# A change to a kernel

A Trainium2 kernel in raw Bass. Each change is traced through the code before it is run; then its result is given, and at the end why.

## The inputs

From the reference program:

~~~python
D_MODEL = 1024
BATCH = 1
SEQ = 512
DEPTH = 2
N_MEM = 256
N_MIXERS = 2
N_A = (DEPTH + 1) // 2
N_B = DEPTH // 2
MIX_WIDTH = D_MODEL
MEM_HEADS = 4
MEM_HEAD_DIM = MIX_WIDTH // 4 // MEM_HEADS
MEM_WIDTH = MEM_HEADS * MEM_HEAD_DIM
MIXER_WIDTH = MIX_WIDTH - MEM_WIDTH
GLA_HEADS = 4
GLA_DV = MIXER_WIDTH // GLA_HEADS
GLA_DK = GLA_DV // 2
GLA_HK = GLA_HEADS * GLA_DK
GLA_GATE_RANK = 16
GLA_GATE_TAU = 16.0
GLA_CHUNK = 64
GLA_IN = 2 * GLA_HK + MIXER_WIDTH + GLA_GATE_RANK + MEM_WIDTH + MIX_WIDTH
DIL_GROUPS = ((128, 1), (512, 4), (2048, 16))
DIL_HEADS = 6
DIL_HEAD_DIM = MIXER_WIDTH // DIL_HEADS
DIL_IN = len(DIL_GROUPS) * 3 * MIXER_WIDTH + MEM_WIDTH + MIX_WIDTH
ROPE_THETA = 500000.0
ROPE_DIM = DIL_HEAD_DIM // 4
NORM_EPS = 1e-6
GRID_W = 64
CTX_LEN = 256
MIX_WIDTH_2 = D_MODEL
NA_HEADS = 6
NA_HEAD_DIM = 64
NA_WIDTH = NA_HEADS * NA_HEAD_DIM
NA_WIN_H = 8
NA_WIN_W = 16
NA_QBLOCK = 16
NA_STRIP = NA_QBLOCK + NA_WIN_W
DIFF_HEADS = 4
DIFF_QK_DIM = 48
def setup_inputs(seed=0):
    out = dict(first_inputs(seed))
    for name, value in second_inputs(seed + 1).items():
        if name != "x":
            out[name + "_2"] = value
    return out
def setup_inputs(seed=0):
    import zlib
    import numpy as np
    out = dict(_drawn_inputs(seed))
    spreads = {}
    factors = {'mem_norm_w': 8.0,
     'norm_w': 2.84,
     'b_gate': 2.716,
     'gla_norm_w': 5.555,
     'na_rpb_2': 8.0,
     'diff_lk2_2': 8.0,
     'conv_b_2': 6.689,
     'conv_ln_b_2': 8.0}
    for name, (base, spread) in spreads.items():
        noise = np.random.default_rng([zlib.crc32(name.encode()), seed]).standard_normal(out[name].shape)
        drawn = base * np.exp(spread * noise) if base else spread * noise
        out[name] = __import__('jax').numpy.asarray(drawn.astype(out[name].dtype))
    for name, factor in factors.items():
        out[name] = (out[name] * factor).astype(out[name].dtype)
    return out
~~~

## The kernel

This version passes the check below. Parts that the changes do not touch are left out, as marked.

~~~python
from contextlib import ExitStack
import itertools
import math
import numpy as np
import concourse.bass as bass
from concourse import mybir
ALU = mybir.AluOpType
ACT = mybir.ActivationFunctionType
F32 = mybir.dt.float32
I32 = mybir.dt.int32
F32R = mybir.dt.float32r
AX_X = mybir.AxisListType.X
AX_XY = mybir.AxisListType.XY
P = 128
D = 1024
KT = D // P
T = 512
TT = T // P
NMEM = 256
CT = NMEM // P
EPS = 1e-6
BANK = 512
BANKS = 8
WCOLS = 512
WSLOTS = 3
WNARROW = 384
MODC = 384
MODS = 3 * D // MODC
GROUP = 32
GROUPS = P // GROUP
UNITS = 4
B_UNITS = 6
HT_BANKS = 5
DEPTH = 3
MH, MD = 4, 64
GH, GK, GV = 4, 96, 192
GCHUNK = 64
GRANK = 16
GTAU = 16.0
BH, BD = 6, 128
BG = 3
DIL = 4
NH, ND = 6, 64
GRID_W, GRID_H = 64, 8
NQB = 4
STRIP = 32
DH, DD, DV = 4, 48, 96
DPAD = 64
CW = 256
CF = CW // P
TAPS = 31
HALO = TAPS // 2
ROW = T + NMEM + 3 * HALO
KEYS = T + NMEM
NEG = -1e30
C_NK, C_NV, C_DK, C_DV, C_NQ, C_NG, C_DQ, C_DG, C_CA, C_CB, C_CG = (
    0, 384, 768, 1152, 1536, 1920, 2304, 2688, 3072, 3328, 3584)
A_Q, A_K, A_V, A_G, A_M, A_GATE = 0, 384, 768, 1536, 1552, 1808
V_C, V_MEM, V_NORM, V_GPRE, V_GPOST, V_GLA, V_SUB, V_CB, V_LG, V_LB = 0, 16, 24, 40, 56, 72, 75, 81, 85, 89
V_BM = 93
V_EARLY = V_GLA
V_ROWS = V_BM + 2 * 3 * D // P
CW_ROWS = 2 * TAPS
STRIP_START = (0, 8, 24, 32)
BIAS_KIND = (0, 1, 1, 2)
BIAS_OFF = (0, -8, -16)
RPB = NH * 15 * 31
RPB_PAD = 16
# ... lines 69 to 81 left out
    half = BD // 4 // 2
# ... lines 83 to 98 left out
    for kind, block in enumerate((0, 1, 3)):
# ... lines 100 to 105 left out
def schedule():
    s = []
    add = lambda readers, *key: s.append((key, readers))
# ... lines 109 to 129 left out
    add("va", "AA", 1)
    add("v", "Aproj", 3)
    for i in (0, 1):
        add("a", "gate", "A", i)
    add("aa", "Ao", 0)
    add("vvvv", "AdS", 1)
    add("va", "AA", 2)
    add("a", "gate", "A", 2)
    add("aa", "Ao", 1)
    add("vvvv", "AdS", 2)
    add("va", "AA", 3)
    add("a", "gate", "A", 3)
    add("aa", "Ao", 2)
    add("vvvv", "AdS", 3)
    add("a", "gate", "A", 4)
    add("aa", "Ao", 3)
    add("a", "gate", "A", 5)
    add("v" * 6, "AoT")
# ... lines 148 to 163 left out
    def modulation():
        n = next(chunk_no)
        if n:
            l, j = divmod(n - 1, MODS)
            add("v", "modC", l, j)
            if j == MODS - 1:
                add("", "modT", l)
        if n < 2 * MODS:
            add("v", "mod", *divmod(n, MODS))
# ... lines 173 to 250 left out
        def turn(slot):
            for n in (2 * slot - 2, 2 * slot - 1):
                if 0 <= n < len(turns):
                    add("a", "dX", l, *turns[n])
            for n in (2 * slot, 2 * slot + 1):
                if n < len(turns):
                    what, t = turns[n]
                    add("v" if t < TT else "a", "dP", l, what, t)
# ... lines 259 to 268 left out
        half = lambda g: add("", "dFp", l, "v", g)
# ... lines 270 to 275 left out
        def beside(n):
            if n == 0:
                add(*values[1])
                turn(5)
                add("vv", "dv", l, 0)
            elif n == 1:
                half(2)
                add("vv", "dv", l, 1)
                turn(6)
            elif n == 3:
                add(*values[2])
# ... lines 287 to 292 left out
    for key, readers in s:
# ... lines 294 to 316 left out
def out_tiles(key):
    return {("wout", "A"): range(TT), ("wout", "B"): range(TT - 1), ("woutl", "B"): (TT - 1,)}[key]
def out_jobs(key):
    tiles = out_tiles(key)
    return [(t, n) for pair in (tiles[0:2], tiles[2:3], tiles[3:4]) for n in range(2) for t in pair]
def split_jobs(key):
    if key[0] in ("nkc", "nq", "nvF", "Bproj"):
        return 3
    return {"gate": 1, "dF": 1, "cv": 2, "qm": 2, "Aqk": 1}.get(key[0], 0)
def split_banks(key, n):
    if key[0] == "cv":
        return [(0, 0), (1, 0), (0, 1), (1, 1)][:n]
    groups = split_jobs(key)
    if key[0] == "gatec":
        return [(0, 1)]
    if key[0] == "nkc":
        return [(g, 1) for g in range(n)]
    if key[0] in ("nq", "nvF", "gate", "dF") and n == 2 * groups:
        return [(g, c) for g in range(groups) for c in range(2)]
    return [(g, 0) for g in range(groups)]
def neighbour_units():
    return [(n, j) for n in range(NQB) for j in range(NH // 2)]
def neighbourhood(add, l):
    units = neighbour_units()
    gates = [step for i in range(KT) for step in ((("a", "gate", "C0", i), ("a", "gatec", "C0", i)) if l == 0 else
                                                  (("", "gatep", "C1", i), ("a", "gate", "C1", i)))]
    def filled(n):
        for _ in range(n):
            step = gates.pop(0)
            add(*step)
            if step[1:] == ("gate", f"C{l}", NH // 2 - 1):
                add("", "gS", l, 0)
    def product(u):
        n, j = units[u]
        add("v" * (j == NH // 2 - 1), "nPV", l, n, j)
    def softmax(u):
        if u < len(units):
            add("", "nM", l, *units[u])
            add("", "nE", l, *units[u])
    filled(2 - l)
    for u in range(DEPTH):
        add("aa", "nS", l, *units[u])
        if u < 2:
            softmax(u)
        if u < 2 or l:
            filled(1)
    add("", "nW", l, *units[0])
    for u, unit in enumerate(units):
        if l == 0 and u:
            product(u - 1)
        add("av", "nT", l, *unit)
        if u + 1 < len(units):
# ... lines 369 to 377 left out
    assert not gates
def turn_banks(key):
    if key[0] == "cvZ":
        return range(BANKS - 1)
    if key[2] == "k" or key[3] >= TT:
        return range(BANKS - 1)
    slot = (6 + key[3] + CT * (key[1] == 0)) // 2 + (key[0] == "dX")
    return (range(BANKS - 1), (4, 5, 6), (4, 6))[max(slot, 4) - 4]
def diff_tiles(l):
    return ([TT + t for t in range(CT)] if l == 0 else []) + list(range(TT))
def diff_items(l):
    return [(t, h) for t in diff_tiles(l) for h in range(DH)]
def diff_stage(add, l, beside):
    tiles, items = diff_tiles(l), diff_items(l)
    todo = []
    def projected(u):
        todo.extend((u, half, piece) for half in range(2) for piece in range(2))
    def project():
        u, half, piece = todo.pop(0)
        add("a" if piece else "", "yo", l, u, half, piece)
    for n in range(len(items) + 2):
        if n >= 2:
            t, h = items[n - 2]
            i = tiles.index(t)
            if h == 0 and i:
                projected(tiles[i - 1])
# ... lines 404 to 411 left out
                add("", "oN", l, tiles[i - 1])
# ... lines 413 to 415 left out
                add("", "nx", tiles[i - 2])
            if todo:
                project()
            if h == 0 and i:
                add("v", "doT", l, tiles[i - 1])
            add("v" if h == DH - 1 else "", "dPV", l, t, h)
        if n == len(items) and l == 0:
            add("vvvv", "hcT", 1)
    before, last = tiles[-2:]
    for half in range(2):
        add("", "yo", l, last, half, 0)
    add("", "oN", l, last)
    add("v", "doT", l, last)
    add("", "yx", l, before)
    add("a", "yo", l, last, 0, 1)
    if l == 0:
        add("", "nx", before)
    add("a", "yo", l, last, 1, 1)
    assert not todo
    add("", "yx", l, last)
    if l == 0:
        add("", "nx", last)
        add("vvv", "nkc", 1)
def fixed_banks(key, i):
    kind = key[0]
    if kind == "dS":
        return (2 * i, 2 * i + 1) if key[2] < TT else (2 * i,)
    if kind == "dT":
        return (4, 5) if key[2] < TT else (4,)
    if kind == "dPV":
        return (6,)
    if kind == "dF" and key[2] == "v":
        return (5,) if i else (7,)
    if kind == "dv":
        return (5,) if i == 0 else (7,) if key[2] == 2 else (6,)
    if kind == "doT":
        return (4,)
    if kind == "yo":
        return (5,) if key[2:4] == (TT - 1, 1) else (7,)
    if kind in ("hcT", "nkc", "nk"):
        return (i,)
    if kind == "hT" and key[1][0] == "C":
        return (3 + i % HT_BANKS,)
    if kind in ("nS", "nT"):
        u = neighbour_units().index(key[2:])
        return (2 * (u % DEPTH) + i,)
    if kind == "nPV":
        return (6,)
    return None
def hybrid_stack_kernel(nc, ins, consts, out):
    steps = schedule()
    base, readers, order_of = {}, [], {}
    for n, (key, who) in enumerate(steps):
        base[key] = len(readers)
        order_of[key] = n
        readers += list(who)
    njobs = {key: len(who) for key, who in steps}
    ordinal, seen = [0] * len(readers), {"a": 0, "v": 0}
    for key, _ in steps:
        emptied = ("nS", *key[1:]) if key[0] == "nE" else key
        if key[0] != "nS":
            for n in range(base[emptied], base[emptied] + njobs[emptied]):
                seen[readers[n]] += 1
                ordinal[n] = seen[readers[n]]
    held, earlier, last_job = [], [], [-1 - i for i in reversed(range(BANKS))]
    for key, who in steps:
        for i in range(len(who)):
            free_ = (7,) if key[0] in ("gate", "gatec") and key[1][0] == "C" else turn_banks(key) if key[0] in ("dP", "dX", "cvZ") else range(BANKS)
            at_ = fixed_banks(key, i) or (min(free_, key=lambda b: last_job[b]),)
            earlier.append(sorted({last_job[b] for b in at_ if last_job[b] >= 0}))
            for b in at_:
                last_job[b] = len(held)
            held.append(at_)
    mem_scale = MD ** -0.5
# ... lines 490 to 492 left out
    with ExitStack() as ctx:
        def sb(name, shape, dt=F32):
            return ctx.enter_context(nc.sbuf_tensor(name, shape, dt))
        def sem(name):
            return ctx.enter_context(nc.semaphore(name))
        def dram(name, shape):
            return nc.dram_tensor(name, shape, F32, kind="Internal").ap()
        arena_cols = 29696
        with (nc.sbuf_tensor("arena", [P, arena_cols], F32) as arena, nc.sbuf_tensor("hT", [P, KT, T], F32) as hT,
              nc.sbuf_tensor("wring", [P, WSLOTS, KT * WCOLS], F32) as wring,
              nc.sbuf_tensor("branch", [P, KT, T], F32) as branch):
# ... lines 504 to 508 left out
        def at(off, *dims, parts=P):
            n = math.prod(dims)
            v = arena[0:parts, off:off + n]
            if len(dims) == 1:
                return v
            names = "abcde"[:len(dims)]
            sizes = {c: d for c, d in zip(names[1:], dims[1:])}
            return v.rearrange(f"p ({' '.join(names)}) -> p {' '.join(names)}", **sizes)
# ... lines 517 to 519 left out
        dil_mask = sb("dil_mask", [P, 3 * P])
# ... lines 521 to 527 left out
        def stats(*dims):
            n = math.prod(dims)
            v = stat[:, cols[0]:cols[0] + n]
            cols[0] += n
            if len(dims) == 1:
                return v
            names = "abcde"[:len(dims)]
            sizes = {c: d for c, d in zip(names[1:], dims[1:])}
            return v.rearrange(f"p ({' '.join(names)}) -> p {' '.join(names)}", **sizes)
# ... lines 537 to 605 left out
        dswap = dil_mask[:, :].rearrange("p (h d) -> p h d", d=DD)
# ... lines 607 to 619 left out
        def dprob(n, half, width):
            l, i = divmod(n, len(diff_items(0)))
            early = ({0: (3072, 3328), 1: (3584, 3840), 2: (0, 256), 3: (3072, 3328)},
                     {0: (0, 768), 1: (3072, 24576), 2: (12288, 26112), 3: (0, 768)})[l]
            if i in early:
                return at(early[i][half], width)
            if i % 3 == 2:
                return at(18688 + half * KEYS, width)
            off = i % 3 * 2 * KEYS + half * KEYS
            return hflat[:, off:off + width]
        dwT = at(20480, 2, TT + CT, P)
        otok = at(22016, 2, DH * DV)
        czn = [at(28664, TT, CW), at(26112, CT, CW)]
        csilu = [at(27008, CF, T), at(28032, CF, NMEM)]
        gmul = at(27008, 2, D)
        ytmp = hflat[:, 3072:4096]
# ... lines 636 to 647 left out
        psum = ctx.enter_context(nc.psum_tensor("psum", [P, BANKS, BANK], F32))
        psum_full = sem("psum_full")
# ... lines 650 to 670 left out
        fw_in, xc_in, x_final, x_saved, x_back, pads_zero, lam_in, lam_dots, lam_exps, lam_ready = (sem(n) for n in (
            "fw_in", "xc_in", "x_final", "x_saved", "x_back", "pads_zero", "lam_in", "lam_dots", "lam_exps",
            "lam_ready"))
        rpb_saved, ebias_saved, bias_ready = (sem(n) for n in ("rpb_saved", "ebias_saved", "bias_ready"))
        bias_in = [sem(f"bias_in{j}") for j in range(NH // 2)]
        nv_saved, strips_in, na_negmax, na_probs, ctx_negmax, ctx_probs = (sem(n) for n in (
            "nv_saved", "strips_in", "na_negmax", "na_probs", "ctx_negmax", "ctx_probs"))
        sub_scaled, gates_ready = sem("sub_scaled"), sem("gates_ready")
        diff_staged, diff_negmax, diff_w, o_sq, o_rstd, o_normed = (sem(n) for n in (
            "diff_staged", "diff_negmax", "diff_w", "o_sq", "o_rstd", "o_normed"))
        conv_done, ln_var, ln_rstd, ln_done = (sem(n) for n in ("conv_done", "ln_var", "ln_rstd", "ln_done"))
        gmul_in, y_gated, y_rstd, x_new, out_saved = (sem(n) for n in ("gmul_in", "y_gated", "y_rstd", "x_new", "out_saved"))
        def bank(key, i):
            return psum[:, held[base[key] + i][0]]
        def claim(pe, key, i):
            for n in earlier[base[key] + i]:
                pe.wait_ge(evac[readers[n]], ordinal[n])
            return bank(key, i)
        def full(eng, key, i):
            eng.wait_ge(psum_full, base[key] + i + 1)
            return bank(key, i)
        def read_by_pe(eng, key):
            eng.wait_ge(psum_full, base[key] + njobs[key])
        def evacuated(eng, key, i=-1):
            n = base[key] + i % njobs[key]
            eng.wait_ge(evac[readers[n]], ordinal[n])
        def cols_of(w, c0, n):
            return w.rearrange("(k p) c -> p k c", p=P)[:, :, c0:c0 + n]
# ... lines 699 to 736 left out
        def chunk(pe, name):
            n = chunk_at[name]
            pe.wait_ge(w_full[n % WSLOTS], loaded(n))
            return slot(n)
        def loads(n):
            return 3 if chunks[n][0][0] == "Bproj" else 1
        def slot(n):
            c = chunks[n][2]
            return wring[:, n % WSLOTS, 0:KT * c].rearrange("p (k c) -> p k c", c=c)
        def loaded(n):
            return 16 * sum(loads(m) for m in range(n % WSLOTS, n + 1, WSLOTS))
        def slot4(n):
            return wring[:, n % WSLOTS, 0:KT * 384].rearrange("p (k s c) -> p k s c", s=3, c=BD)
        def gate_chunk(ph, i):
            if ph == "A":
                return ("gate", ph, i // 3), (i % 3) * P
            if ph == "B":
                n = (i >= 3) + (i >= 5)
                return ("gate", ph, n), (i - (0, 3, 5)[n]) * P
            return (f"g{i // 3}", int(ph[1])), (i % 3) * P
# ... lines 757 to 779 left out
        def head_split(n):
            return n >= split_at[("gate", "A", 0), 0]
        def lo_count(n):
            return sum(head_split(m) == head_split(n) for m in range(n + 1))
        def split_room(n):
            u = split_place(n) - WSLOTS
            if n < split_bounds[0]:
                return (28672, 10240, 11264)[u]
            if n < before_mem:
                return (26112, 17408, 18432)[u]
            if n < split_bounds[1]:
                return (4096, 5120, 13312)[u]
            if n < split_bounds[2]:
                return (24576, 6144, 7168)[u]
            return 6144 + KT * P * u
# ... lines 795 to 799 left out
        def av_parts(i):
            at_ = chunk_at["Av", min(i, 1)]
            c, k = chunks[at_][2], ((0, KT), (0, KT - 1), (KT - 1, KT))[i]
            rest = wring_r[:, at_ % WSLOTS, 0:KT * c].rearrange("p (k c) -> p k c", c=c)
            return at_, slot(at_)[:, k[0]:k[1]], av_hi[i], rest[:, k[0]:k[1]]
        def av_pair(half, k):
            i = 0 if half == 0 else 1 + k // (KT - 1)
            j = k - (KT - 1) * (i == 2)
            _, _, hi, rest = av_parts(i)
            return hi[:, j], rest[:, j]
# ... lines 810 to 813 left out
        def wide_parts(name, l, n, q):
            at_ = chunk_at[name, l, n]
            room = wide_room[name, l][4 * n + q]
            part = lambda ring: ring[:, at_ % WSLOTS, 2 * q * WCOLS:(2 * q + 2) * WCOLS]
            return at_, part(wring), arena_r[:, room:room + 2 * WCOLS], part(wring_r)
        def wide_hi_count(name, l, n, q):
            return wide_list.index((name, l, n, q)) + 1
        def out_count(name, l, st, k):
            return out_list.index((name, l, st, k)) + 1
        def last_use(n):
            key, g = split_list[n]
            if key[0] == "nkc":
                return base["nk", key[1]] + njobs["nk", key[1]]
            if key[0] == "gate" and key[1] == "C0":
                return base["gatec", "C0", key[2]] + 1
            last = max(i for i, (group, _) in enumerate(split_banks(key, njobs[key])) if group == g)
            return base[key] + last + 1
# ... lines 831 to 879 left out
        def hi_at(key, k):
            return KT * hi_keys.index(key) + k + 1
# ... lines 882 to 893 left out
        d_w, d_rec = stats(4, 1), stats(2, 2, DH)
        o_ss, o_rs = stats(TT + CT, DH), stats(TT + CT, DH)
        ln_st, ln_mv, ln_rs = stats(6), stats(3, 2, 2), stats(3, 2)
        y_ss, y_rs = stats(2, 2), stats(2, 2)
# ... lines 898 to 915 left out
        def stage_at(key):
            return stages.index(key)
        def stage_key(n):
            return ("dX", *stages[n][1:])
        def roped_at(key):
            return roped.index(key)
        all_diff = [(l, t, h) for l in range(2) for t, h in diff_items(l)]
        def diff_at(l, t, h):
            return all_diff.index((l, t, h))
        def diff_step(kind, n):
            return (kind, *all_diff[n])
        def diff_tile(l, t):
            return l * (TT + CT) + diff_tiles(l).index(t)
        def o_order(l, t):
            return diff_tile(l, t) + 1
        def halves(t, half):
            if t < TT:
                return psum[:, 2 * half:2 * half + 2, 0:KEYS // 2]
            return psum[:, 2 * half, 0:NMEM]
        def yo_at(l, t):
            return t - TT if t >= TT else CT + t if l == 0 else TT + CT + t
        def ln_pair(l, i):
            return 3 * l + i
        def bprob_tile(g, n):
            if g == 0:
                return bprob[:, P:2 * P] if n == 0 else bprob[:, 2 * n * P:(2 * n + 2) * P]
            return bprob[:, (4 + 4 * g + n) * P:(5 + 4 * g + n) * P]
        def dil_tile(g, n):
            if g == 0:
                return 3 + n // 2, (n % 2) * 2 * P, P if n == 0 else 0
            return 4 + g, n * P, P * g
        def gates_silu(l, part, st):
            return 3 * l + 1 + part + st
        def strips_free(eng, l, n, j):
            if neighbour_units().index((n, j)) < len(nprobT[l]):
                eng.wait_ge(nv_saved, 16 * (l + 1))
        def unit_no(l, n, j):
            return l * len(neighbour_units()) + neighbour_units().index((n, j))
        def bias_no(l, n, j):
            return (l * 3 + BIAS_KIND[n]) * (NH // 2) + j + 1
        def self_bias(pool, l, kind, j):
            if (l, kind) == (0, 0):
                pool.wait_ge(const_in, 48)
            pool.wait_ge(bias_in[j], 16 * GRID_H * (3 * l + kind + 1))
            v = bias[:, j]
            nc.gpsimd.tensor_tensor(v, v, na_mask[:, kind].unsqueeze(1).to_broadcast([P, 2, GRID_H * STRIP]),
                                    ALU.add).then_inc(bias_ready, 1)
        PT_BANKS = ((0, 4), (4, 3), (7, 4), (11, 4))
        PT_TILES = (1, 2, 3, 4, 5, 6, 7, 8, 9, 10, 11, 12, 13, 14, 15)
        DS_BANK = {0: (0, 0), 1: (1, 0), 2: (0, 1), 3: (1, 1), 4: (3, 0), 5: (2, 0), 6: (3, 1)}
        DS_LAST = (2, 3, 5, 6)
        VECS_IN = 16 * 7
        VECS2_IN = 16 * 21
        X_SAVED = (16, 16 * (1 + TT))
        def mod_key(n):
            return ("mod", *divmod(n, MODS))
# ... lines 972 to 1008 left out
        def _(sp):
            def late_vectors():
                n_vec = 0
                def piece(r, c, src):
                    sp.dma_start(vrows2[r - V_EARLY:r - V_EARLY + src.shape[0], c:c + src.shape[1]], src).then_inc(vecs2_in, 16)
                    return 1
# ... lines 1015 to 1039 left out
                sp.dma_start(greset, consts["gla_reset"]).then_inc(gla_in, 16)
                sp.dma_start(dil_mask[:, :], consts["dil_mask"]).then_inc(const_in, 16)
                sp.dma_start(na_mask[:, :, :], consts["na_mask"]).then_inc(const_in, 16)
                sp.dma_start(diff_rope[:, :, :, :], consts["diff_rope"]).then_inc(const_in, 16)
            for t in range(CT):
                sp.dma_start(memraw[:, t], ins["mem"][0, t * P:(t + 1) * P]).then_inc(mem_in[t], 16)
            for _, what, arg in sync_items():
# ... lines 1047 to 1128 left out
                elif what == "gmul":
# ... lines 1130 to 1135 left out
                    for c in range(2):
                        sp.dma_start(gmul[:, c], gate_dram[l, c].partition_broadcast(P)).then_inc(gmul_in, 16)
            for t in range(TT):
                sp.wait_ge(x_new, TT + CT + t + 1)
                sp.dma_start(out[0].rearrange("(t p) d -> p t d", p=P)[:, t], x[:, t]).then_inc(out_saved, 16)
            sp.wait_ge(out_saved, 16 * TT)
        @block.gpsimd
        def _(pool):
            count = {"chain": 0}
            def chained(ins):
                count["chain"] += 1
                ins.then_inc(pool_chain, 1)
                pool.wait_ge(pool_chain, count["chain"])
            def root(rs, ss, n, done):
                chained(nc.gpsimd.tensor_scalar(rs, ss, 1.0 / n, EPS, ALU.mult, ALU.add))
                width = rs.shape[1]
                nc.gpsimd.tensor_tensor(rs, rs, minus_half[:, 0:width], ALU.pow).then_inc(done, 1)
            def norm_roots(ph, t):
                _, _, _, ss, rs = norms[ph]
                pool.wait_ge(sq_done, norm_no[ph, t])
                root(rs[:, t:t + 1], ss[:, t:t + 1], D, rstd_ready)
# ... lines 1157 to 1172 left out
            for key, _ in steps:
# ... lines 1174 to 1243 left out
                elif kind == "dPV":
                    l, t, h = key[1:]
                    if h == DH - 1:
                        pool.wait_ge(o_sq, o_order(l, t))
                        root(o_rs[:, t, :], o_ss[:, t, :], DV, o_rstd)
                elif kind == "cvT":
# ... lines 1250 to 1254 left out
                        chained(nc.gpsimd.tensor_scalar(rs, ln_mv[:, i, :, 1], 1.0, EPS, ALU.mult, ALU.add))
                        nc.gpsimd.tensor_tensor(rs, rs, minus_half[:, 0:2], ALU.pow).then_inc(ln_rstd, 1)
                elif kind == "yo" and key[3:] == (1, 1):
                    l, t = key[1:3]
                    n = yo_at(l, t)
                    b = n % 2
                    evacuated(pool, key)
                    if n >= 2:
                        pool.wait_ge(x_new, n - 1)
                    chained(nc.gpsimd.tensor_tensor(y_rs[:, b, 0:1], y_ss[:, b, 0:1], y_ss[:, b, 1:2], ALU.add))
                    root(y_rs[:, b, 1:2], y_rs[:, b, 0:1], D, y_rstd)
                elif kind == "yx" and key[1] == 0:
                    t = key[2]
                    if t < TT:
                        pool.wait_ge(x_new, yo_at(0, t) + 1)
                        pool.dma_start(x_dram[1, t * P:(t + 1) * P], x[:, t]).then_inc(x_saved, 16)
                    norm_roots("C1" if t < TT else "c1", t % TT)
        @block.scalar
        def _(act):
            count = {"chain": 0}
            def chained(ins):
                count["chain"] += 1
                ins.then_inc(act_chain, 1)
                act.wait_ge(act_chain, count["chain"])
            def free(ins):
                ins.then_inc(evac["a"], 1)
            def move(out, in_, scale=1.0):
                return nc.scalar.activation(out, in_, ACT.Copy, scale=scale)
            def square(ph, t):
                src, dst, _, ss, _ = norms[ph]
                if ph == "c1":
                    dst = cxn1
                nc.scalar.activation(dst[:, t], src[:, t], ACT.Square, accum_out=ss[:, t:t + 1]).then_inc(sq_done, 1)
            def squares_b(key):
                for t in out_tiles(key):
                    evacuated(act, key, out_jobs(key).index((t, 1)))
                    square("F", t)
                    if t != TT - 2:
                        act.wait_ge(x_final, t + 1)
                        square("C0", t)
            def rows(r, src, n):
                act.dma_start(vrows[r:r + n, :], src).then_inc(vecs_in, 16)
            act.dma_start(ident[:, :], consts["ident"]).then_inc(vecs_in, 16)
# ... lines 1298 to 1303 left out
            for key, _ in steps:
# ... lines 1305 to 1336 left out
                elif kind == "outs":
# ... lines 1338 to 1341 left out
                    else:
                        read_by_pe(act, ("gate", "B", 7))
                        act.wait_ge(mem_gated, 2)
                        act.wait_ge(dil_out, max(k for k in rows if k < BH) + 1)
                    for k in rows:
                        move(out_parts[st][0][:, k], out_rows[st][:, k]).then_inc(out_hi, 1)
# ... lines 1348 to 1363 left out
                elif kind in ("hT", "hcT"):
                    l, c, dst, n = (int(key[1][1]), 0, hT_hi, T) if kind == "hT" else (key[1], 1, hcT_hi, NMEM)
                    for k in range(KT):
                        b = full(act, key, k * n // T)
                        lo = (k * n) % T
                        nc.scalar.activation(dst[:, k], b[:, lo:lo + n], ACT.Identity, bias=modv[:, l, 1, k, c:c + 1],
                                             scale=modv[:, l, 0, k, c:c + 1]).then_inc(hi_ready, 1)
                elif kind == "Av":
                    for i in range(0, 8, 2):
# ... lines 1373 to 1582 left out
                elif kind == "dS":
# ... lines 1584 to 1588 left out
                    for half in range(2):
                        src = halves(t, half)
                        dst = dprob(n, half, width)
                        if t < TT:
                            dst = dst.rearrange("p (b k) -> p b k", b=2)
                        act.wait_ge(diff_negmax, 2 * n + half + 1)
                        free(nc.scalar.activation(dst, src, ACT.Exp, bias=d_neg[:, n % 4, half:half + 1], scale=diff_scale,
                                                  accum_out=d_s[:, n % 4, half:half + 1]))
                elif kind == "dT":
                    l, t, h = key[1:]
                    n = diff_at(l, t, h)
                    full(act, key, 0)
                    if t < TT:
                        free(move(dwT[:, n % 2].rearrange("p (b k) q -> p b (k q)", b=2), psum[:, 4:6, 0:3 * P]))
                    else:
                        free(move(dwT[:, n % 2, TT:].rearrange("p k q -> p (k q)"), psum[:, 4, 0:CT * P]))
                elif kind == "cvZ":
                    l = key[1]
                    for i in range(njobs[key]):
                        st, f = divmod(i, CF)
                        n, c = (T, NMEM)[st], 2 * l + f
                        free(nc.scalar.activation(csilu[st][:, f], full(act, key, i)[:, 0:n], ACT.Silu,
                                                  bias=vec[:, V_LB + c:V_LB + c + 1], scale=vec[:, V_LG + c:V_LG + c + 1]))
                elif kind == "yo" and key[4]:
                    l, t, half = key[1:4]
                    n = yo_at(l, t)
                    if n >= 2:
                        act.wait_ge(y_rstd, n - 1)
                    b = bank(key, 0)
                    act.wait_ge(y_gated, 2 * n + half + 1)
                    junk = cxn1[:, t % TT if l == 0 else 0]
                    free(nc.scalar.activation(junk[:, half * BANK:(half + 1) * BANK], b, ACT.Square,
                                              accum_out=y_ss[:, n % 2, half:half + 1]))
                elif kind == "yx" and key[1] == 0:
                    t = key[2]
                    act.wait_ge(x_new, yo_at(0, t) + 1)
                    square("C1" if t < TT else "c1", t % TT)
                if key in mod_after:
                    n = mod_after[key]
# ... lines 1628 to 1633 left out
        def _(dve):
            count = {"chain": 0}
            taps = [0, 0]
            def chained(ins_):
                count["chain"] += 1
                ins_.then_inc(dve_chain, 1)
                dve.wait_ge(dve_chain, count["chain"])
            def free(ins_):
                return ins_.then_inc(evac["v"], 1)
            def mul(out, a, b):
                return nc.vector.tensor_tensor(out, a, b, ALU.mult)
            def scaled(out, a, s):
                return nc.vector.tensor_scalar(out, a, s, None, ALU.mult)
            def norm_scale(ph, t):
                src, dst, _, _, rs = norms[ph]
                dve.wait_ge(rstd_ready, norm_no[ph, t])
                scaled(dst[:, t], src[:, t], rs[:, t:t + 1]).then_inc(xn_ready, 1)
            def final_norm(t):
                dve.wait_ge(rstd_ready, norm_no["F", t])
                nc.vector.scalar_tensor_tensor(x[:, t], x[:, t], norms["F"][4][:, t:t + 1], fw,
                                               ALU.mult, ALU.mult).then_inc(x_final, 1)
                norm_scale("C0", t)
# ... lines 1656 to 1674 left out
            def diff_combine(n):
                l, t, h = all_diff[n]
                evacuated(dve, ("dS", l, t, h))
                rec, s, w = d_rec[:, diff_tile(l, t) % 2, :, h], d_s[:, n % 4], d_w[:, n % 4]
                chained(nc.vector.reciprocal(rec, s))
                chained(nc.vector.scalar_tensor_tensor(w, s[:, 0:1], lam[:, l:l + 1], rec[:, 1:2], ALU.mult, ALU.mult))
                width = KEYS if t < TT else NMEM
                p1, p2 = dprob(n, 0, width), dprob(n, 1, width)
                nc.vector.scalar_tensor_tensor(p1, p2, w, p1, ALU.mult, ALU.add).then_inc(diff_w, 1)
            for key, _ in steps:
                kind = key[0]
# ... lines 1686 to 1723 left out
                elif kind == "modT":
# ... lines 1725 to 1731 left out
                    nc.vector.tensor_copy(modv[:, l, 1], b[:, 0])
                    mul(gatev.rearrange("p c k -> p k c"), b[:, 2], per_feature(V_GPOST)).then_inc(gate_row, 1)
                elif kind == "memT":
                    for i in (1, 3):
# ... lines 1736 to 1853 left out
                    def mem_normalise(i):
                        evacuated(dve, key, i)
                        chained(nc.vector.reciprocal(m_rec[:, ph, i], m_sum[:, ph, i]))
                        mul(mprob[:, i], mprob[:, i],
                            m_rec[:, ph, i].unsqueeze(2).to_broadcast([P, 2, NMEM])).then_inc(mem_probs, 1)
# ... lines 1859 to 1984 left out
                elif kind == "BPV":
# ... lines 1986 to 1991 left out
                    evacuated(dve, ("gate", "B", h))
                    mul(branch[:, h], branch[:, h], bsum).then_inc(dil_out, 1)
                elif kind == "subs":
                    l, i = key[1:]
# ... lines 1996 to 2032 left out
                elif kind == "dP":
                    l, what, t = key[1:]
                    if t < TT:
# ... lines 2036 to 2049 left out
                        evacuated(dve, key)
                        nc.vector.tensor_tensor(st, st, dswap, ALU.add).then_inc(diff_staged, 1)
                        dve.wait_ge(diff_staged, roped_at(key) + 1)
                elif kind == "dv":
                    for i, tiles in enumerate((range(TT, TT + CT), range(TT))):
# ... lines 2055 to 2099 left out
                elif kind == "cW":
# ... lines 2101 to 2103 left out
                    v = cprob[:, h % 2]
                    mul(v, v, c_rec[:, h % 2].unsqueeze(2).to_broadcast([P, CT, NMEM])).then_inc(ctx_probs, 1)
                elif kind == "cPV":
                    l, h = key[1:]
# ... lines 2108 to 2111 left out
                elif kind == "dS":
# ... lines 2113 to 2117 left out
                    for i in range(2):
                        full(dve, key, i)
                        chained(nc.vector.reduce_max(d_max[:, p, i:i + 1], halves(t, i), AX_XY if t < TT else AX_X))
                        scaled(d_neg[:, p, i:i + 1], d_max[:, p, i:i + 1], -diff_scale).then_inc(diff_negmax, 1)
                elif kind == "dPV":
                    l, t, h = key[1:]
                    n = diff_at(l, t, h)
                    if (t, h) == diff_items(l)[-2]:
                        diff_combine(n + 1)
                    if h == DH - 1:
                        m = diff_tile(l, t)
                        o = otok[:, m % 2]
                        by_head = lambda v: v.rearrange("p (h d) -> p h d", d=DV)
                        free(mul(by_head(o), by_head(full(dve, key, 0)[:, 0:DH * DV]),
                                 d_rec[:, m % 2, 0].unsqueeze(2).to_broadcast([P, DH, DV])))
                        evacuated(dve, key)
                        sq = dswap.rearrange("p h d -> p (h d)")
                        chained(mul(sq, o, o))
                        nc.vector.tensor_reduce(o_ss[:, t], by_head(sq), AX_X, ALU.add).then_inc(o_sq, 1)
                elif kind == "oN":
                    l, t = key[1:]
                    m = diff_tile(l, t)
                    dve.wait_ge(o_rstd, o_order(l, t))
                    v = otok[:, m % 2].rearrange("p (h d) -> p h d", d=DV)
                    mul(v, v, o_rs[:, t].unsqueeze(2).to_broadcast([P, DH, DV])).then_inc(o_normed, 1)
                elif kind == "doT":
                    l, t = key[1:]
                    dst = branch if t < TT else cbranch
                    dve.wait_ge(sub_scaled, 3 * (l + 1))
                    v = dst[:, 3:6, (t % TT) * P:(t % TT + 1) * P]
                    free(mul(v, full(dve, key, 0)[:, 0:3 * P].rearrange("p (f q) -> p f q", f=3), v))
# ... lines 2149 to 2169 left out
                elif kind == "cvZ":
                    l = key[1]
                    for i in range(njobs[key]):
# ... lines 2173 to 2175 left out
                        dve.wait_ge(gates_ready, gates_silu(l, 1, st))
                        mul(dst, dst, csilu[st][:, f]).then_inc(ln_done, 1)
                elif kind == "nx":
                    t = key[1]
                    norm_scale("C1" if t < TT else "c1", t % TT)
                elif kind == "yo" and key[4]:
                    l, t, half = key[1:4]
                    dve.wait_ge(gmul_in, 32 * (l + 1))
                    if yo_at(l, t):
                        dve.wait_ge(x_new, yo_at(l, t))
                    span = slice(half * BANK, (half + 1) * BANK)
                    mul(ytmp[:, span], full(dve, key, 0), gmul[:, t // TT, span]).then_inc(y_gated, 1)
                elif kind == "yx":
                    l, t = key[1:]
                    n = yo_at(l, t)
                    row = x[:, t] if t < TT else xc[:, t - TT]
                    dve.wait_ge(y_rstd, n + 1)
                    dve.wait_ge(x_back if t < TT else xc_back, 16 * (l + 1))
                    nc.vector.scalar_tensor_tensor(row, ytmp, y_rs[:, n % 2, 1:2], row, ALU.mult, ALU.add).then_inc(x_new, 1)
        @block.tensor
        def _(pe):
            def done(ins_):
                ins_.then_inc(psum_full, 1)
            def product(out, pairs):
                pairs = list(pairs)
                for i, (lhsT, rhs) in enumerate(pairs):
                    ins_ = nc.tensor.matmul(out, lhsT, rhs, start=i == 0, stop=i == len(pairs) - 1)
                return ins_
            def features(out, w, c0, m, rhs):
                return product(out, ((w[:, k, c0:c0 + m], rhs[:, k]) for k in range(KT)))
            def turn_tokens(pe, key, src, k):
                b = claim(pe, key, k)
                for t in range(TT):
                    ins_ = turn(b[:, t * P:(t + 1) * P], src[:, t, k * P:(k + 1) * P])
                done(ins_)
# ... lines 2211 to 2247 left out
            def tokens(out, lhs, t, w, c0, n):
                return product(out, ((lhs[:, k, t * P:(t + 1) * P], w[:, k, c0:c0 + n]) for k in range(KT)))
            def turn(out, in_):
                n = in_.shape[0]
                return nc.tensor.transpose(out, in_, ident[0:n, 0:n])
            def norm_in(ph):
                pe.wait_ge(xn_ready, norm_pe[ph])
            for key, _ in steps:
# ... lines 2256 to 2548 left out
                elif kind == "dX":
                    l, what, t = key[1:]
                    key_p = ("dP", l, what, t)
                    if t < TT:
                        pe.wait_ge(diff_staged, roped_at(key_p) + 1)
                    else:
                        evacuated(pe, key_p)
# ... lines 2556 to 2649 left out
                elif kind == "dT":
                    l, t, h = key[1:]
                    n = diff_at(l, t, h)
                    pe.wait_ge(diff_w, n + 1)
                    claim(pe, key, 0)
                    weights = dprob(n, 0, KEYS if t < TT else NMEM)
# ... lines 2656 to 2668 left out
                    cut = slice(h * DV, (h + 1) * DV)
                    ins_ = product(psum[:, 6, cut], ((dwT[:, n % 2, k], dv[:, k, cut]) for k in tiles))
                    if h == DH - 1:
                        done(ins_)
                elif kind == "doT":
                    l, t = key[1:]
                    pe.wait_ge(o_normed, o_order(l, t))
                    b = claim(pe, key, 0)
                    for f in range(3):
                        ins_ = turn(b[:, f * P:(f + 1) * P], otok[:, diff_tile(l, t) % 2, f * P:(f + 1) * P])
                    done(ins_)
                elif kind == "cvT":
                    l = key[1]
# ... lines 2682 to 2699 left out
                elif kind == "yo":
# ... lines 2701 to 2704 left out
                        claim(pe, ("yo", l, t, half, 1), 0)
                        pe.wait_ge(ln_done, CF * (2 + l))
                        evacuated(pe, ("nPV", l, *neighbour_units()[-1]) if t < TT else ("cPV", l, NH - 1))
                    else:
                        evacuated(pe, ("doT", l, t))
                    src, tt = (branch if t < TT else cbranch), t % TT
                    for k in ((0, 1, 2, 6), (7, 3, 4, 5))[piece]:
                        ins_ = nc.tensor.matmul(b, src[:, k, tt * P:(tt + 1) * P], w[:, k], start=k == 0, stop=k == 5)
                    if piece:
                        done(ins_)
_INS = ['x', 'mem', 'mem_norm_w', 'norm_w', 'w_memkv', 'w_out', 'w_in_a', 'w_gate_up', 'b_gate', 'gla_norm_w', 'w_in_b',
        'final_norm_w', 'c_2', 'ctx_2', 'c_ctx_2', 'w_mod_2', 'b_mod_2', 'g_pre_2', 'g_post_2', 'w_in_2', 'w_out_2',
        'na_rpb_2', 'diff_lq1_2', 'diff_lk1_2', 'diff_lq2_2', 'diff_lk2_2', 'diff_subln_g_2', 'conv_w_2', 'conv_b_2',
        'conv_ln_g_2', 'conv_ln_b_2']
def kernel(**inputs):
# ... lines 2720 to 2723 left out
    for name in _INS:
        a = np.ascontiguousarray(inputs[name])
        arrays[f"in_{name}"] = a
        ins[name] = nc.dram_tensor(f"in_{name}", a.shape, mybir.dt.from_np(a.dtype), kind="ExternalInput").ap()
    for name, a in constants().items():
        arrays[f"const_{name}"] = a
        consts[name] = nc.dram_tensor(f"const_{name}", a.shape, mybir.dt.from_np(a.dtype), kind="ExternalInput").ap()
    out = nc.dram_tensor("out", (1, T, D), F32, kind="ExternalOutput").ap()
# ... lines 2732 to 2735 left out
~~~

## The check

Each version is built for the chip and then run in the instruction-level simulator with its race detector on. The run must end, and the outputs must be finite and agree with the reference within bounds. A version can fail by a data race, a semaphore race, a deadlock, NaN or inf, wrong values, a read of memory that it has not written, or a refusal by the build. The simulator fills memory that was never written with NaN and refuses most reads of bytes that still belong to an earlier tile.

## Change 1, to the kernel above

~~~diff
--- before.py
+++ after.py
@@ -133,12 +133,12 @@
         add("a", "gate", "A", i)
     add("aa", "Ao", 0)
     add("vvvv", "AdS", 1)
+    add("a", "gate", "A", 2)
     add("va", "AA", 2)
-    add("a", "gate", "A", 2)
     add("aa", "Ao", 1)
     add("vvvv", "AdS", 2)
+    add("a", "gate", "A", 3)
     add("va", "AA", 3)
-    add("a", "gate", "A", 3)
     add("aa", "Ao", 2)
     add("vvvv", "AdS", 3)
     add("a", "gate", "A", 4)
@@ -353,13 +353,14 @@
         if u < len(units):
             add("", "nM", l, *units[u])
             add("", "nE", l, *units[u])
-    filled(2 - l)
+    filled(1)
     for u in range(DEPTH):
         add("aa", "nS", l, *units[u])
-        if u < 2:
+        if u < 2 and l == 0:
             softmax(u)
-        if u < 2 or l:
-            filled(1)
+        filled(1)
+        if u < 2 and l:
+            softmax(u)
     add("", "nW", l, *units[0])
     for u, unit in enumerate(units):
         if l == 0 and u:
@@ -394,7 +395,7 @@
         todo.extend((u, half, piece) for half in range(2) for piece in range(2))
     def project():
         u, half, piece = todo.pop(0)
-        add("a" if piece else "", "yo", l, u, half, piece)
+        add("v" if piece else "", "yo", l, u, half, piece)
     for n in range(len(items) + 2):
         if n >= 2:
             t, h = items[n - 2]
@@ -419,18 +420,18 @@
             if h == 0 and i:
                 add("v", "doT", l, tiles[i - 1])
             add("v" if h == DH - 1 else "", "dPV", l, t, h)
-        if n == len(items) and l == 0:
-            add("vvvv", "hcT", 1)
+    if l == 0:
+        add("vvvv", "hcT", 1)
     before, last = tiles[-2:]
     for half in range(2):
         add("", "yo", l, last, half, 0)
     add("", "oN", l, last)
     add("v", "doT", l, last)
     add("", "yx", l, before)
-    add("a", "yo", l, last, 0, 1)
+    add("v", "yo", l, last, 0, 1)
     if l == 0:
         add("", "nx", before)
-    add("a", "yo", l, last, 1, 1)
+    add("v", "yo", l, last, 1, 1)
     assert not todo
     add("", "yx", l, last)
     if l == 0:
@@ -472,15 +473,15 @@
     njobs = {key: len(who) for key, who in steps}
     ordinal, seen = [0] * len(readers), {"a": 0, "v": 0}
     for key, _ in steps:
-        emptied = ("nS", *key[1:]) if key[0] == "nE" else key
-        if key[0] != "nS":
+        emptied = {"nE": ("nS", *key[1:]), "oN": ("dPV", *key[1:], DH - 1)}.get(key[0], key)
+        if key[0] not in ("nS", "dPV"):
             for n in range(base[emptied], base[emptied] + njobs[emptied]):
                 seen[readers[n]] += 1
                 ordinal[n] = seen[readers[n]]
     held, earlier, last_job = [], [], [-1 - i for i in reversed(range(BANKS))]
     for key, who in steps:
         for i in range(len(who)):
-            free_ = (7,) if key[0] in ("gate", "gatec") and key[1][0] == "C" else turn_banks(key) if key[0] in ("dP", "dX", "cvZ") else range(BANKS)
+            free_ = range(BANKS - 1) if key[0] == "nq" else (7,) if key[0] in ("gate", "gatec") and key[1][0] == "C" else turn_banks(key) if key[0] in ("dP", "dX", "cvZ") else range(BANKS)
             at_ = fixed_banks(key, i) or (min(free_, key=lambda b: last_job[b]),)
             earlier.append(sorted({last_job[b] for b in at_ if last_job[b] >= 0}))
             for b in at_:
@@ -676,10 +677,10 @@
         nv_saved, strips_in, na_negmax, na_probs, ctx_negmax, ctx_probs = (sem(n) for n in (
             "nv_saved", "strips_in", "na_negmax", "na_probs", "ctx_negmax", "ctx_probs"))
         sub_scaled, gates_ready = sem("sub_scaled"), sem("gates_ready")
-        diff_staged, diff_negmax, diff_w, o_sq, o_rstd, o_normed = (sem(n) for n in (
-            "diff_staged", "diff_negmax", "diff_w", "o_sq", "o_rstd", "o_normed"))
+        diff_staged, diff_negmax, diff_w, o_sq, o_rstd = (sem(n) for n in (
+            "diff_staged", "diff_negmax", "diff_w", "o_sq", "o_rstd"))
         conv_done, ln_var, ln_rstd, ln_done = (sem(n) for n in ("conv_done", "ln_var", "ln_rstd", "ln_done"))
-        gmul_in, y_gated, y_rstd, x_new, out_saved = (sem(n) for n in ("gmul_in", "y_gated", "y_rstd", "x_new", "out_saved"))
+        gmul_in, y_sq, y_rstd, x_new, out_saved = (sem(n) for n in ("gmul_in", "y_sq", "y_rstd", "x_new", "out_saved"))
         def bank(key, i):
             return psum[:, held[base[key] + i][0]]
         def claim(pe, key, i):
@@ -1258,7 +1259,7 @@
                     l, t = key[1:3]
                     n = yo_at(l, t)
                     b = n % 2
-                    evacuated(pool, key)
+                    pool.wait_ge(y_sq, 2 * n + 2)
                     if n >= 2:
                         pool.wait_ge(x_new, n - 1)
                     chained(nc.gpsimd.tensor_tensor(y_rs[:, b, 0:1], y_ss[:, b, 0:1], y_ss[:, b, 1:2], ALU.add))
@@ -1602,6 +1603,16 @@
                         free(move(dwT[:, n % 2].rearrange("p (b k) q -> p b (k q)", b=2), psum[:, 4:6, 0:3 * P]))
                     else:
                         free(move(dwT[:, n % 2, TT:].rearrange("p k q -> p (k q)"), psum[:, 4, 0:CT * P]))
+                elif kind == "dPV" and njobs[key]:
+                    l, t = key[1:3]
+                    b = full(act, key, 0)
+                    act.wait_ge(diff_w, diff_at(l, t, DH - 1) + 1)
+                    if o_order(l, t) > 1:
+                        act.wait_ge(o_rstd, o_order(l, t) - 1)
+                    for h in range(DH):
+                        ins_ = nc.scalar.activation(dil_mask[:, h * DV:(h + 1) * DV], b[:, h * DV:(h + 1) * DV], ACT.Square,
+                                                    scale=d_rec[:, diff_tile(l, t) % 2, 0, h:h + 1], accum_out=o_ss[:, t, h:h + 1])
+                    ins_.then_inc(o_sq, 1)
                 elif kind == "cvZ":
                     l = key[1]
                     for i in range(njobs[key]):
@@ -1614,11 +1625,10 @@
                     n = yo_at(l, t)
                     if n >= 2:
                         act.wait_ge(y_rstd, n - 1)
-                    b = bank(key, 0)
-                    act.wait_ge(y_gated, 2 * n + half + 1)
+                    b = full(act, key, 0)
                     junk = cxn1[:, t % TT if l == 0 else 0]
-                    free(nc.scalar.activation(junk[:, half * BANK:(half + 1) * BANK], b, ACT.Square,
-                                              accum_out=y_ss[:, n % 2, half:half + 1]))
+                    nc.scalar.activation(junk[:, half * BANK:(half + 1) * BANK], b, ACT.Square,
+                                         accum_out=y_ss[:, n % 2, half:half + 1]).then_inc(y_sq, 1)
                 elif kind == "yx" and key[1] == 0:
                     t = key[2]
                     act.wait_ge(x_new, yo_at(0, t) + 1)
@@ -2124,22 +2134,14 @@
                     n = diff_at(l, t, h)
                     if (t, h) == diff_items(l)[-2]:
                         diff_combine(n + 1)
-                    if h == DH - 1:
-                        m = diff_tile(l, t)
-                        o = otok[:, m % 2]
-                        by_head = lambda v: v.rearrange("p (h d) -> p h d", d=DV)
-                        free(mul(by_head(o), by_head(full(dve, key, 0)[:, 0:DH * DV]),
-                                 d_rec[:, m % 2, 0].unsqueeze(2).to_broadcast([P, DH, DV])))
-                        evacuated(dve, key)
-                        sq = dswap.rearrange("p h d -> p (h d)")
-                        chained(mul(sq, o, o))
-                        nc.vector.tensor_reduce(o_ss[:, t], by_head(sq), AX_X, ALU.add).then_inc(o_sq, 1)
                 elif kind == "oN":
                     l, t = key[1:]
                     m = diff_tile(l, t)
                     dve.wait_ge(o_rstd, o_order(l, t))
-                    v = otok[:, m % 2].rearrange("p (h d) -> p h d", d=DV)
-                    mul(v, v, o_rs[:, t].unsqueeze(2).to_broadcast([P, DH, DV])).then_inc(o_normed, 1)
+                    by_head = lambda v: v.rearrange("p (h d) -> p h d", d=DV)
+                    chained(mul(o_rs[:, t], o_rs[:, t], d_rec[:, m % 2, 0]))
+                    free(mul(by_head(otok[:, m % 2]), by_head(full(dve, ("dPV", l, t, DH - 1), 0)[:, 0:DH * DV]),
+                             o_rs[:, t].unsqueeze(2).to_broadcast([P, DH, DV])))
                 elif kind == "doT":
                     l, t = key[1:]
                     dst = branch if t < TT else cbranch
@@ -2184,7 +2186,8 @@
                     if yo_at(l, t):
                         dve.wait_ge(x_new, yo_at(l, t))
                     span = slice(half * BANK, (half + 1) * BANK)
-                    mul(ytmp[:, span], full(dve, key, 0), gmul[:, t // TT, span]).then_inc(y_gated, 1)
+                    dve.wait_ge(y_sq, 2 * yo_at(l, t) + half + 1)
+                    free(mul(ytmp[:, span], full(dve, key, 0), gmul[:, t // TT, span]))
                 elif kind == "yx":
                     l, t = key[1:]
                     n = yo_at(l, t)
@@ -2672,7 +2675,7 @@
                         done(ins_)
                 elif kind == "doT":
                     l, t = key[1:]
-                    pe.wait_ge(o_normed, o_order(l, t))
+                    evacuated(pe, ("dPV", l, t, DH - 1))
                     b = claim(pe, key, 0)
                     for f in range(3):
                         ins_ = turn(b[:, f * P:(f + 1) * P], otok[:, diff_tile(l, t) % 2, f * P:(f + 1) * P])
~~~

### Trace

1. Hunks in order.
 - `schedule`: gate A 2 and gate A 3 move ahead of AA 2 and AA 3.
 - `neighbourhood`: the first fill becomes one step and each of the three nS trips fills one. For l=1 the fill precedes `softmax`.
 - `yo` piece 1 changes reader from "a" to "v", in `project` and for the last tile.
 - `hcT` moves from the trip `n == len(items)` to after the loop (banks 0 to 3).
 - Ordinals: the job of dPV (bank 6) is counted at oN.
 - `nq` draws from banks 0 to 6.
 - Semaphores `o_normed` and `y_gated` go; `y_sq` arrives. Pool waits `y_sq`.
 - ScalarE gains a dPV branch: squares into `dil_mask`, sums into `o_ss`. ScalarE `yo` squares without `free`.
 - VectorE: dPV loses its evacuation; oN scales from PSUM into `otok`; `yo` waits `y_sq` and frees.
 - PE doT waits the dPV evacuation.

2. Do ordinals agree with the increments? dPV adds "v" only for h=3, so a tile has one job. `emptied` maps ("oN", l, t) to ("dPV", l, t, 3), and the loop skips dPV. VectorE walks `steps` and calls `free` once in oN, none in dPV. For yo, `free(mul(ytmp...` is the one VectorE increment, at the step that counts it, and ScalarE's branch no longer calls `free`. Both counters match, provided each tile has one oN: the loop adds `tiles[i - 1]`, and the tail adds `last`. The condition around the loop's oN is left out.

3. Could PE wait on an oN lying behind it? Take the second tile, h=0. The printed order is oN for `tiles[i - 1]`, nx, project, doT, dPV(h=0). So VectorE reaches oN(previous) without passing the new dPV. oN waits `o_rstd`; Pool's root waits `o_sq`; ScalarE's dPV waits for the old job, complete on PE. No cycle. PE's bank 6 claim is in left-out lines; `earlier` for that job names the previous dPV job, whose ordinal now falls at oN. The tail runs yo(last, 0, 0), yo(last, 1, 0), oN, doT; the yo jobs hold banks 7 and 5, so neither needs bank 6.

4. Does ScalarE's dPV read ready bytes? `full` needs the job's `psum_full`; `act.wait_ge(diff_w, diff_at(l, t, DH - 1) + 1)` covers all four reciprocals. For the final item VectorE combines at the second-last dPV (`diff_combine(n + 1)`), before PE's final dT needs it. The scale is `d_rec[:, m % 2, 0, h:h+1]`, a [P, 1] SBUF operand, and ScalarE may read PSUM. Columns h·96 to h·96+96 end at 384, equal to the 3·128 columns of `dil_mask`. One increment sits on the fourth activation; the Trainium skill (PSUM) gives ScalarE's queue as strict FIFO with updates on completion, so it stands for all four.

5. Is `dil_mask` shared unsafely? `dswap` views the same bytes, and VectorE uses it in dP. The visible `beside` issues turn 5 at n=0 and turn 6 at n=1; slots for l=0 reach (6+3+2)//2 = 5, with dX one later. The first dPV with h=3 is at n=5. VectorE waits `diff_staged` after its last `dswap` read, then produces `diff_w`, which ScalarE awaits: ordered. For l=1, VectorE's dP follows oN of tile 3, which waited on `o_rstd`, hence on Pool, hence on the last `o_sq`: ordered. Between tiles ScalarE rewrites the same columns after `o_rstd >= o_order - 1`, so that rewrite is ordered too.

6. Values. The old code normalised o = psum·rec. The new sum is of (psum·rec)² per head over 96 columns, root divides by `DV`, then `o_rs` is multiplied by rec and by psum: the same product. `chained` orders the short product before its use. Pool wrote `o_rs` and `o_rstd` covers that. `d_rec` parity m % 2 is rewritten only for tile m+2, after oN(m) on VectorE, which waited for the ScalarE reader.

7. PSUM: can ScalarE and VectorE meet in one bank? Bank 6: ScalarE, then `o_rstd`, then oN. Bank 7 or 5 for yo: ScalarE squares, `y_sq`, then VectorE waits `2 * yo_at(l, t) + half + 1`. For n=0 the waits are 1 and 2; for n=11 they are 23 and 24, equal to the ScalarE increments in order. PE's next claim waits VectorE's free, therefore both readers. This closes collisions.

8. What did the removed `y_gated` wait order? ScalarE's `junk` in l=1 is always `cxn1[:, 0]`. For tile n the explicit wait is only `y_rstd >= n - 1`, which covers tile n−2. Is tile n−1's write ordered? PE's claim of bank 7 for yo(n, 0) waits the VectorE free of yo(n−1, 1), which waited `y_sq` 2n. So `full` carries it. The last tile's half 1 is in bank 5, yet ScalarE already observed half 0's `full`. For l=0, ScalarE's own c1 square and junk share a row; the square waits `x_new`, which goes back through `yx`, `y_rstd` and Pool to that tile's `y_sq`.

9. `y_ss`: Pool reads at `y_sq >= 2n + 2`, and ScalarE reuses the slot after tile n's `y_rstd`. `ytmp`: VectorE waits `x_new >= yo_at` before overwriting; yx(before) precedes yo(last, 0, 1) in the tail. Pool's `x_new >= n - 1` is unchanged. No circular wait: yo(n) needs yx(n−1), issued earlier on VectorE.

10. `otok`: VectorE writes slot m % 2 in oN(m); PE read it for doT(m−2), whose result VectorE already evacuated. doT on PE waits `evacuated(pe, ("dPV", l, t, DH - 1))`, the increment on the `otok` write itself. Closed by that line.

11. `hcT` after the loop: banks 0 to 3 were last held by dS jobs, freed by ScalarE before. Its transposes need c1 nx steps, which come earlier, and nkc still follows. The destination's aliases are left out; the move only delays its writes past the last dPV.

12. Gates: l=0 fills 1+3 = 4, formerly 2+2 = 4; l=1 fills 1+3 = 4, formerly 1+3. The later pops are unaffected, so `assert not gates` sees the same total. gatep and gate keep their order in bank 7. `nq` over seven banks takes at most six distinct oldest banks and claims each. The moved A gates draw banks from the same generated list; where their split weights are made is left out.

13. Weighing: no fault follows from printed lines. The riskiest new access is ScalarE's write to `dil_mask` against `dswap`, closed by the `diff_w` wait, and in the other direction by `dve.wait_ge(o_rstd, o_order(l, t))`. Residual risk lies in unseen split-weight steps around the moved A gates and in `hcT` aliasing. The forecast is a pass.

Verdict before the run: it passes the check (chance of passing: 75 in 100).

### Result

The version failed with a data race.

~~~text
RaceCondition: Single-core race (core 0)
READ(hT) without proper synchronization with prior op WRITE(hT) which is DVE instruction #1306, but this READ is only synchronized with DVE instructions through #1305.
Prior Instruction I-5638 : DVE TensorTensor wait:S[psum_full]>=603 out=[dt.float32@hT_set+3072:[[4096, 128], [1, 512]]] in=[dt.float32@psum_set+3584:[[4096, 128], [1, 512]], dt.float32@arena_set+27008:[[29696, 128], [1, 512]]] op=AluOpType.mult  update:S[evac_vector]++1
Current Instruction I-5648 : DVE TensorScalarPtr wait:S[x_back]>=16 out=[dt.float32@arena_set+3072:[[29696, 128], [1, 1024]]] in=[dt.float32@hT_set+3072:[[4096, 128], [1, 1024]], dt.float32@stat_set+659:[[680, 128], [1, 1]], dt.float32@arena_set+3072:[[29696, 128], [1, 1024]]] op0=AluOpType.mult reverse0=False op1=AluOpType.add reverse1=False apply_transpose=False is_tensor_scalar_addr=False is_scalar_tensor_tensor=True is_tensor_tensor_scan=False negate_second_output=False  update:S[x_new]++1
~~~

## Trying a fix

VectorE instruction #1306, I-5638, writes `ytmp[:, 0:512]` (hT+3072) from bank 7 (psum+3584): it is the half 0 product of `yo`. I-5648 is `yx`, which reads all 1024 columns of `ytmp`. It knows VectorE only through #1305. Before the change ScalarE squared after `y_gated`, so `y_rstd` implied that both products had landed. The new `y_sq` increments are made before the products, on VectorE's own waits, and `yx` still waits only `y_rstd` and `x_back`. Step 9 ordered the overwrite of `ytmp` but not this read. The row at arena+3072 is likely `x[:, 3]`, the last tile, where no doT wait lies between. The repair must supply completion of both products. Waiting in `yx` for the evacuation of the half 1 job does so for every tile and both layers, since half 0 frees earlier in the same count.

~~~diff
--- before.py
+++ after.py
@@ -2193,4 +2193,5 @@
                     n = yo_at(l, t)
                     row = x[:, t] if t < TT else xc[:, t - TT]
+                    evacuated(dve, ("yo", l, t, 1, 1))
                     dve.wait_ge(y_rstd, n + 1)
                     dve.wait_ge(x_back if t < TT else xc_back, 16 * (l + 1))
~~~

The wait counts the VectorE increment on the half 1 product, and the half 0 increment comes before it, so `yx` sees both halves of `ytmp`. Both products precede `yx` in the schedule, so it cannot deadlock, and no count changes. `x_new` still covers the products for later users of hT. The risk left is a second fault, in layer 1 or in left-out aliases of the moved `hcT`, which the stop at this race hid. Chance of passing: 82 in 100.

The patched version passed the check.

The run confirms that waiting for the half 1 evacuation in `yx` closes the reported race, and that neither layer hid a second fault from the check; the patched version was not run on a chip. The patch cures the fault and keeps the whole change. It gives up only the freedom of VectorE to issue `yx` before its own last product has completed. That arena+3072 is `x[:, 3]` stays a guess, since the lines that place `x` are left out; that tile 3 is the last follows from the printed `diff_tiles`. That both products precede `yx` is printed for the last two tiles only. For the tiles whose `yx` is added inside the loop it rests on left-out lines, and the finished run bears it out.

## Why change 1 failed

The rule, from the message and the Trainium skill's Vector engine page: issue order does not secure a same-engine read after write. VectorE needs a wait or an explicit drain that covers its own product. Before the change that cover came round through other engines, from `y_gated` to ScalarE's square, Pool's root and `y_rstd`.

Harm on a chip is unclear: the page measured stale tails behind an immediate reader and none with one intervening operation. Half 0 has such an operation; half 1 directly precedes the last tile's `yx`, which reaches that half late. The check runs only in the simulator.

The trace in hindsight. Step 8 asked what the removed `y_gated` had ordered, but pursued only `junk`. Step 9 then treated `ytmp` as a buffer to be overwritten: "VectorE waits `x_new >= yo_at` before overwriting". Neither asked what makes the product complete before `yx` reads it. Following `y_rstd` back through Pool's `pool.wait_ge(y_sq, 2 * n + 2)` ends at ScalarE's square, which now precedes the product, so the gap was visible.

Step 7 also counts wrongly: `yo_at` ends at TT + CT + 3 = 9, not 11, so the last waits are 19 and 20; its conclusion stands. Step 8's claim that bank 7 waits for the previous tile's half 1 does not hold after a last tile, whose half 1 sits in bank 5; that junk row differs at the l=0 to l=1 passage. Step 13's "no fault follows from printed lines" is false: the missing cover of `ytmp` follows from the printed diff and the printed tail of `diff_stage`. The patched version passed with the moved gates and the later `hcT`, the two places that step held riskiest among the unseen lines.

To carry over. When a change moves an engine's step ahead of a product that it used to follow, trace every semaphore that step feeds back to the product's reader; a VectorE reader of VectorE data still needs a wait or an explicit drain that covers the write.
